# A change to a kernel

A Trainium2 kernel in raw Bass. Each change is traced through the code before it is run; then its result is given, and at the end why.

## The inputs

From the reference program:

~~~python
D_MODEL = 1024
BATCH = 1
SEQ = 1024
DEPTH = 2
DEC_BATCH = 8
DEC_SEQ = 8
PAST_LEN = 8192
PAGE_SIZE = 128
N_EVEN = (DEPTH + 1) // 2
N_ODD = DEPTH // 2
HEAD_DIM = 64
SB_HEADS = 8
SB_WIDTH = SB_HEADS * HEAD_DIM
SB_BLOCK = 128
SSM_WIDTH = D_MODEL // 2
SSM_GROUP = 16
SSM_GROUPS = SSM_WIDTH // SSM_GROUP
SSM_STATE = 64
DIL_PATTERNS = ((128, 1), (512, 4), (2048, 16))
DIL_HEADS = 4
DIL_WIDTH = DIL_HEADS * HEAD_DIM
DIL_BLOCK = 128
ML_HEADS = 4
ML_HEAD_DIM = 128
ML_WIDTH = ML_HEADS * ML_HEAD_DIM
ML_CHUNK = 64
D_FF = 4 * D_MODEL
ROPE_THETA = 10000.0
LN_EPS = 1e-5
DN_ALPHA = (2 * DEPTH) ** 0.25
DN_BETA = (8 * DEPTH) ** -0.25
EVEN_IN = 3 * SB_WIDTH + SSM_WIDTH
EVEN_OUT = SB_WIDTH + SSM_WIDTH
ODD_IN = 3 * len(DIL_PATTERNS) * DIL_WIDTH + 4 * ML_WIDTH + 2 * ML_HEADS
ODD_OUT = DIL_WIDTH + ML_WIDTH
kernel_name = "hybrid_sb_s5_dilated_mlstm_step"
~~~

The reference program's inputs, by name, type and shape:

~~~text
x_prompt: float32 [1, 1024, 1024]
x_sample: float32 [8, 8, 1024]
cache_sb_kv: float32 [1, 640, 128, 2, 8, 64]
state_ssm: float32 [1, 8, 2, 32, 64]
cache_dil0_kv: float32 [1, 8, 128, 2, 4, 64]
cache_dil1_kv: float32 [1, 8, 512, 2, 4, 64]
cache_dil2_kv: float32 [1, 8, 2048, 2, 4, 64]
state_mlstm_c: float32 [1, 8, 4, 128, 128]
state_mlstm_n: float32 [1, 8, 4, 128]
state_mlstm_m: float32 [1, 8, 4]
page_table: int32 [8, 64]
w_in_even: float32 [1, 1024, 2048]
w_out_even: float32 [1, 1024, 1024]
sb_bias: float32 [1, 8]
ssm_lambda_re: float32 [1, 32, 64]
ssm_lambda_im: float32 [1, 32, 64]
ssm_log_dt: float32 [1, 32]
ssm_b_re: float32 [1, 32, 64, 16]
ssm_b_im: float32 [1, 32, 64, 16]
ssm_c_re: float32 [1, 32, 16, 64]
ssm_c_im: float32 [1, 32, 16, 64]
ssm_d: float32 [1, 32, 16]
ssm_w_glu: float32 [1, 512, 512]
w_in_odd: float32 [1, 1024, 4360]
w_out_odd: float32 [1, 768, 1024]
mlstm_b_if: float32 [1, 2, 4]
ln_mix_g: float32 [2, 1024]
ln_mix_b: float32 [2, 1024]
ln_ffn_g: float32 [2, 1024]
ln_ffn_b: float32 [2, 1024]
ffn_w1: float32 [2, 1024, 4096]
ffn_w2: float32 [2, 4096, 1024]
~~~

## The kernel

This version passes the check below. Parts that the changes do not touch are left out, as marked.

~~~python
from contextlib import ExitStack
import numpy as np
import concourse.bass as bass
import concourse.mybir as mybir
F32 = mybir.dt.float32
I32 = mybir.dt.int32
F32R = mybir.dt.float32r
ALU = mybir.AluOpType
ACT = mybir.ActivationFunctionType
AX = mybir.AxisListType
P = 128
SEQ = 1024
DB, DS = 8, 8
NSMP = DB * DS
NT = SEQ + NSMP
D = 1024
KD = D // P
# ... lines 18 to 29 left out
def next_left(nc):
    return (nc._sbuf_addr_for_side("left") + 31) // 32 * 32
class Kernel:
    def __init__(self, nc, io, ctx):
        self.nc, self.io, self.ctx = nc, io, ctx
        self.ident = ctx.enter_context(nc.sbuf_tensor("ident", [P, P], F32))
        self.eps = ctx.enter_context(nc.sbuf_tensor("eps", [P, 1], F32))
        self.sems, self.late = [], []
        self.x = self.xT = None
        self.x_given = [io["x_prompt"][0, t * P:(t + 1) * P, :] for t in range(TT - 1)] + [io["x_sample"].rearrange("b s d -> (b s) d")]
# ... lines 40 to 44 left out
        self.xT = ctx.enter_context(self.nc.sbuf_tensor(name, [P, KD, NT], F32))
    def high_xT(self, name):
        return self.nc.alloc_sbuf_tensor_at(name, [P, KD, NT], F32R, offset=self.xT_at)
    def sem(self, name):
        self.sems.append(self.nc.alloc_semaphore(name))
        return self.sems[-1]
    def late_sem(self, name, value):
        sem = self.nc.alloc_semaphore(name)
# ... lines 53 to 58 left out
class HighWeights:
    def __init__(self, raw_at, first, second):
        self.raw_at, self.pieces = raw_at, (first, second)
    def part(self, k):
        half = self.pieces[0].shape[1]
        return self.pieces[k // half][:, k % half, :]
class Ahead:
    def __init__(self, K, name, shape, source, side="right", at=None):
        self.K, self.source, self.ctx = K, source, ExitStack()
        if at is None:
            self.w = self.ctx.enter_context(K.nc.sbuf_tensor(name, shape, F32, side=side))
        else:
            self.w = K.nc.alloc_sbuf_tensor_at(name, shape, F32, offset=at)
        self.ready = K.nc.alloc_semaphore(name + "_ld")
# ... lines 73 to 75 left out
    def close(self):
        self.ctx.close()
        self.K.sems.append(self.ready)
# ... lines 79 to 83 left out
    def __init__(self, eng, sem, base=0):
        self.eng, self.sem, self.n, self.base = eng, sem, 0, base
# ... lines 86 to 94 left out
    nc, io = K.nc, K.io
# ... lines 96 to 99 left out
        sb = lambda name, shape, dt=F32: ctx.enter_context(nc.sbuf_tensor("pe_" + name, shape, dt))
# ... lines 101 to 107 left out
        raw_at, high_at = [base, base + half, qT_at, uT_at], [base + 2 * half, base + 3 * half, qT_at + half, uT_at + half]
        raw, wL, wH = ([at(f"{n}{i}", places[i], dt) for i in range(4)] for n, places, dt in (("raw", raw_at, F32), ("wl", raw_at, F32R), ("wh", high_at, F32R)))
        kn, pad = sb("kn", [P, 2, 512]), sb("pad", [P, NTP - NT])
        banks = [ctx.enter_context(nc.psum_tensor(f"pe_b{i}", [P, 512], F32)) for i in range(NB)]
        turn_b = [ctx.enter_context(nc.psum_tensor(f"pe_t{i}", [P, 4, P], F32)) for i in range(2)]
        x_loaded, w_loaded = [K.sem(f"pe_x{i}") for i in range(RING)], [K.sem(f"pe_w{i}") for i in range(4)]
        ident_loaded, turned, x_high, x_low, padded = (K.sem("pe_" + n) for n in ("id", "trn", "xh", "xl", "pad"))
        w_high, w_low, done, v_stored, const_set = (K.sem("pe_" + n) for n in ("wh", "wl", "done", "vst", "const"))
# ... lines 116 to 121 left out
        units = [(s, "v", t, 0, HALF) for t in range(TT) for s in range(2)]
# ... lines 123 to 143 left out
        def high_tile(a, t):
            r = rows_of(t)
            for h in range(2):
                a.wait_ge(turned, 2 * t + h + 1)
                a.activation(xH[:, 4 * h:4 * h + 4, t * P:t * P + r], turn_b[h][:, :, 0:r], ACT.Copy).then_inc(x_high, 1)
        def low_tile(v, t):
            r = rows_of(t)
            for h in range(2):
                f, cols = slice(4 * h, 4 * h + 4), slice(t * P, t * P + r)
                v.wait_ge(x_high, 2 * t + h + 1)
                v.tensor_tensor(xL[:, f, cols], turn_b[h][:, :, 0:r], xH[:, f, cols].bitcast(F32), ALU.subtract).then_inc(x_low, 1)
# ... lines 155 to 298 left out
    def __init__(self, K, ctx):
        self.K = K
        sb = lambda name, shape, dt=F32: ctx.enter_context(K.nc.sbuf_tensor("si_" + name, shape, dt, side="right"))
        self.table = sb("table", [1, DB * NPAGES], I32)
        self.bias, self.mask = sb("bias", [P, 1]), sb("mask", [P, 2, 4, NSMP])
        self.hmask, self.sel = sb("hmask", [P, 2, P]), sb("sel", [P, 4, 2 * DS])
        self.table_loaded, self.loaded, self.cleared = K.sem("si_tab"), K.sem("si_ld"), K.sem("si_clr")
        self.kv_loaded = [[K.sem(f"si_kv{i}_{b}") for b in range(2)] for i in range(SLOTS)]
        self.cache = K.io["cache_sb_kv"][0].rearrange("n (p r) c h d -> n p r (c h d)", r=2)
        self.kv = []
# ... lines 309 to 316 left out
        io = self.K.io
# ... lines 318 to 351 left out
def stick_both(K, T, I, factors):
    nc, io = K.nc, K.io
    blocks = prompt_blocks()
    NB, NU, CH = len(blocks), 2 * len(blocks), PIECE * P
    with ExitStack() as ctx:
        sb = lambda name, shape, dt=F32: ctx.enter_context(nc.sbuf_tensor("ss_" + name, shape, dt))
        newacc = sb("newacc", [P, 4, P])
        places = [next_left(nc)]
# ... lines 360 to 367 left out
        kv, kv_loaded, bias, mask, hmask, sel = I.kv, I.kv_loaded, I.bias, I.mask, I.hmask, I.sel
# ... lines 369 to 385 left out
        to = ctx.enter_context(nc.psum_tensor("ss_to", [P, 512], F32))
        op = to[:, CH:CH + P]
        S = {n: K.sem("ss_" + n) for n in (
            "set", "qbd", "zn", "dve", "wn", "wnt", "wntc", "pvn", "newacc", "k_turned", "logits",
            "share", "kept", "summed", "weights", "w_turned", "wT_ready", "pv_done", "om", "sel", "out", "znc", "nkept", "nsh")}
# ... lines 391 to 570 left out
                def weigh(g):
                    v.wait_ge(S["share"], g + 1)
                    if g >= 1:
                        v.wait_ge(S["w_turned"], g)
                    v.tensor_tensor(w[:, :, :, :], z[:, :].rearrange("p (a q r) -> p r q a", a=2, r=2),
                                    left[:, g % 2, 1:2 * PAGE + 1].rearrange("p (a q r) -> p r q a", a=2, r=2), ALU.mult).then_inc(S["weights"], 1)
# ... lines 577 to 803 left out
GELU_A, GELU_B = 0.044715, 2 * (2 / np.pi) ** 0.5
LC = DS
NCH = SEQ // LC
NC = NCH + DB
QUARTER = 4
LAGS = [(0, 3), (3, 3), (6, 2)]
class SpaceInputs:
    def __init__(self, K, ctx):
        self.K = K
        sb = lambda name, shape: ctx.enter_context(K.nc.sbuf_tensor("s5i_" + name, shape, F32, side="right"))
        self.lam, self.ldt, self.ssm_d = sb("lam", [P, 2, SJ]), sb("ldt", [P, SJ]), sb("d", [P, 4])
        self.bn = sb("bn", [P, 2, SJ, SC])
        self.loaded = K.nc.alloc_semaphore("s5i_ld")
    LOADS = 7
    def load(self, sp):
        io, ld = self.K.io, self.loaded
        flat = lambda n: io[n][0].rearrange("g p -> (g p)").rearrange("(j p) -> p j", p=P)
        with self.K.nc.allow_non_contiguous_dma(reason="small"):
# ... lines 822 to 829 left out
class SpaceFactors:
    def __init__(self, K, I, ctx):
        self.K, self.I = K, I
        sb = lambda name, shape: ctx.enter_context(K.nc.sbuf_tensor("s5f_" + name, shape, F32, side="right"))
        self.cf, self.pw = sb("cf", [P, 24, SJ]), sb("pw", [P, 2, LC + 1, SJ])
        self.bb, self.tmpb = sb("bb", [P, 2, SJ, SC]), sb("tmpb", [P, SJ, SC])
        self.m8 = self.cf[:, 3, :]
        self.dt_set, self.lrdt_set, self.mag_set, self.red_set, self.trig_set, self.own = (
            K.sem("s5f_" + n) for n in ("dt", "lrdt", "mag", "red", "trig", "own"))
        self.pad_own, self.pad_zero = K.sem("s5f_pad"), K.sem("s5f_pz")
        self.c_loaded, self.h0_loaded = K.nc.alloc_semaphore("s5f_cld"), K.nc.alloc_semaphore("s5f_h0ld")
# ... lines 841 to 845 left out
        io = self.K.io
        with self.K.nc.allow_non_contiguous_dma(reason="small"):
# ... lines 848 to 889 left out
        a.activation(m8, lrdt, ACT.Exp, scale=float(LC)).then_inc(self.mag_set, 1)
# ... lines 891 to 895 left out
    def vector(self, v):
# ... lines 897 to 902 left out
        tt = lambda o, x, y, op: step(v.tensor_tensor(o, x, y, op))
# ... lines 904 to 974 left out
        while m < NCH:
            nj = min(SJ, QUARTER * NCH // m)
            for j in range(0, SJ, nj):
# ... lines 978 to 987 left out
                tt(E[:, 1, js, m:2 * m], ta, tb_, ALU.add)
                yield
            m *= 2
def state_space(K, T, I, F):
    nc, io = K.nc, K.io
    uT = T["uT"]
    K.sems.extend([I.loaded, F.c_loaded, F.h0_loaded])
    with ExitStack() as ctx:
# ... lines 996 to 1007 stand in the diff
        tiny = F.tmpb[:, :, :].rearrange("p j c -> p (j c)").rearrange("p (r j b) -> p r j b", r=2, j=SJ)
        CA = x_flat[:, 0:2 * LC * SJ * 2 * SC].rearrange("p (r t j c) -> p r t j c", r=2, t=LC, j=SJ)
        ring = K.x[:, TT - 1, :].rearrange("p (a n) -> p a n", a=2)
        h0n, cn = F.h0n, F.cn
        outs = work[0:2 * DB, 0, 0:SJ * P].rearrange("p (j s) -> p j s", j=SJ)
        X = flat2(T["kT"][:, :, :]).rearrange("p (r j k) -> p r j k", r=2, j=SJ)
        H = flat2(T["v"][:, :, :])[:, 0:2 * SJ * NC].rearrange("p (r j k) -> p r j k", r=2, j=SJ)
        W = LC * SJ * SC
# ... lines 1016 to 1020 left out
        banks = [ctx.enter_context(nc.psum_tensor(f"s5_b{i}", [P, 512], F32)) for i in range(8)]
        xb, kb, tb = banks[0:4], banks[4:6], banks[6:8]
        y_set = [banks[4:7], banks[0:3]]
        S = {n: K.sem("s5_" + n) for n in ("padz", "kz", "caz", "own",
                                           "cturn", "cS", "hturn", "h0", "wturn", "bT", "kd", "KT", "xd", "xc", "cat", "ca",
                                           "tapped", "rin", "pin", "scan", "pback", "Hset", "Hn", "yd", "yc", "lastr", "fin", "fturn", "osem", "sto")}
        pw, m8, E = F.pw, F.m8, F.E
        halves = [(SS * a, slice(SC * a, SC * a + SC)) for a in range(2)]
        with nc.Block() as block:
            @block.sync
            def _(sp):
                sp.wait_ge(S["tapped"], 1)
                sp.dma_start(wg[:, :, :], io["ssm_w_glu"][0].rearrange("(k p) n -> p k n", p=P)).then_inc(wg_loaded, 16)
                sp.wait_ge(S["osem"], 5)
# ... lines 1035 to 1049 left out
            def _(a):
# ... lines 1051 to 1055 left out
                for r in range(2):
                    a.wait_ge(S["cturn"], r + 1)
                    for lo, cols in halves:
                        src = tb[r][lo:lo + SS, :].rearrange("p (j c) -> p j c", c=2 * SC)[:, :, cols]
                        for dst in (cS[lo:lo + SS, r], cpad[lo:lo + SS, r, :, cols]):
                            a.activation(dst, src, ACT.Copy, scale=1.0 if r == 0 else -1.0).then_inc(S["cS"], 1)
# ... lines 1062 to 1064 left out
                a.activation(h0[:, 1], src[:, 1], ACT.Copy, scale=-1.0).then_inc(S["h0"], 1)
# ... lines 1066 to 1078 left out
                for q in range(4):
                    a.wait_ge(S["xd"], q + 1)
                    for jj in range(4):
# ... lines 1082 to 1090 stand in the diff
                step = Chain(v, own)
                tt = lambda o, x, y, op: step(v.tensor_tensor(o, x, y, op))
                ts = lambda o, x, s1, s2, o1, o2=None: step(v.tensor_scalar(o, x, s1, s2, o1, o2) if o2 is not None else v.tensor_scalar(o, x, s1, None, o1))
# ... lines 1094 to 1096 left out
                def output_weights():
                    ap1 = lambda r: pw[:, r, 1:LC + 1, :].unsqueeze(3).to_broadcast([P, LC, SJ, SC])
# ... lines 1099 to 1111 left out
                def forward(q):
# ... lines 1113 to 1134 left out
                def back(q):
# ... lines 1136 to 1148 left out
                def keep(q):
                    u = by_chunk(uT, q)
                    for n, (t0, nt) in enumerate(LAGS):
                        v.wait_ge(S["yd"], 3 * q + n + 1)
                        v.scalar_tensor_tensor(u[:, t0:t0 + nt, :], u[:, t0:t0 + nt, :], I.ssm_d[:, q:q + 1],
                                               y_set[q % 2][n][:, 0:nt * NC].rearrange("p (t k) -> p t k", k=NC),
                                               ALU.mult, ALU.add).then_inc(S["yc"], 1)
                def sample_finals():
                    wide8 = lambda r: pw[:, r, LC, :].unsqueeze(2).to_broadcast([P, SJ, DB])
                    xs = lambda r: X[:, r, :, NCH:NC]
# ... lines 1159 to 1161 left out
                    tt(b_, h0[:, 1], wide8(1), ALU.mult)
                    tt(a_, a_, b_, ALU.add)
                    tt(finals[:, :, :, 0], a_, xs(0), ALU.add)
                    beside(v.tensor_tensor(a_, h0[:, 0], wide8(1), ALU.mult))
                    tt(b_, h0[:, 1], wide8(0), ALU.mult)
# ... lines 1167 to 1182 stand in the diff
                for r in range(2):
                    for q in range(4):
                        mm = pe.transpose(tb[r][:, q * P:(q + 1) * P], cn[:, r, q].rearrange("p a b -> p (a b)"), K.ident[:, :])
# ... lines 1186 to 1208 left out
                tokens = lambda q: by_chunk(uT, q)
# ... lines 1210 to 1220 left out
                def taps(q):
                    if q == 1:
                        pe.wait_ge(S["xc"], 16)
                    if q >= 2:
                        pe.wait_ge(S["yc"], 3 * (q - 1))
                    pe.wait_ge(S["KT"], 8)
                    pe.wait_ge(S["cS"], 8)
                    for n, (t0, nt) in enumerate(LAGS):
                        for lag in range(t0 + nt):
                            t = max(lag, t0)
                            mm = pe.matmul(y_set[q % 2][n][:, (t - t0) * NC:nt * NC], KT[:, lag, q, :], tokens(q)[:, t - lag:t0 + nt - lag, :],
                                      start=(lag == 0), stop=False, skip_group_check=True)
                    return mm
                def outputs(q):
                    pe.wait_ge(S["Hn"], q + 1)
                    pe.wait_ge(S["ca"], 1)
                    for n, (t0, nt) in enumerate(LAGS):
                        for t in range(nt):
                            for r in range(2):
                                for jj in range(4):
                                    lo = 2 * SC * jj
                                    mm = pe.matmul(y_set[q % 2][n][lo:lo + 2 * SC, t * NC:(t + 1) * NC], CA[:, r, t0 + t, 4 * q + jj, :],
                                                   H[:, r, 4 * q + jj, :], start=False, stop=(t == nt - 1 and r == 1), skip_group_check=True)
                        mm.then_inc(S["yd"], 1)
                for q in range(4):
                    states(q)
                taps(0)
                taps(1)
# ... lines 1249 to 1280 stand in the diff
        places = lambda x, s: x[:, tokens(s)].rearrange("p (t k) -> p t k", k=NC)
        with nc.Block() as block:
            @block.sync
            def _(sp):
                sp.wait_ge(T["stored"], 48)
                ahead.start(sp)
            @block.vector
# ... lines 1288 to 1338 stand in the diff
        gb, given_gb = sb("gb", [P, 2, D]), sb("ggb", [P, 2, D]) if given else None
        stats, agg, std, rstd = sb("stats", [P, TT, 2, 6]), sb("agg", [P, TT, 2]), sb("std", [P, TT]), sb("rstd", [P, TT])
        out_b = ahead.banks
# ... lines 1342 to 1348 stand in the diff
        centred, scaled, normed, turned, high, split = (K.sem(f"{tag}_{n}") for n in ("cen", "scl", "nrm", "trn", "high", "low"))
        with nc.Block() as block:
            @block.sync
            def _(sp):
                def load(t):
                    sp.dma_start(K.x[0:rows_of(t), t, :], residual[t]).then_inc(x_loaded[t], 16)
                load(0)
                if given:
                    for n in range(2):
                        sp.dma_start(given_gb[:, n, :], given[n].partition_broadcast(P)).then_inc(given_loaded, 16)
                sp.dma_start(gb[:, 0, :], gain.partition_broadcast(P)).then_inc(gb_loaded, 16)
                sp.dma_start(gb[:, 1, :], bias.partition_broadcast(P)).then_inc(gb_loaded, 16)
# ... lines 1361 to 1367 left out
            def _(pe):
                def project(t):
                    r = rows_of(t)
                    for c in range(2):
                        u = 2 * t + c
                        if u >= 4:
# ... lines 1374 to 1386 stand in the diff
                        mm.then_inc(done, 1)
                def turn(t):
                    r = rows_of(t)
# ... lines 1390 to 1398 left out
                if high_w is None:
                    pe.wait_ge(weights.ready, 16)
                def early(u):
# ... lines 1402 to 1404 left out
                    unit_of_up(pe, out_b[(u + 2) % 4], u, ahead.high, ahead.low, high_part, low).then_inc(ahead.early, 1)
                for t in range(TT + LAG):
# ... lines 1407 to 1410 left out
                    if t == TT - 1:
                        pe.wait_ge(ahead.low_set, 1)
# ... lines 1413 to 1418 left out
            def _(v):
                step = Chain(v, steps)
                def add(t):
# ... lines 1422 to 1428 left out
                    for c in range(2):
                        cols = slice(c * 512, (c + 1) * 512)
                        v.wait_ge(done, 2 * t + c + 1)
# ... lines 1432 to 1450 left out
                def split_low(t):
                    r = rows_of(t)
                    for h in range(2):
                        v.wait_ge(high, 2 * t + h + 1)
                        f, cols = slice(4 * h, 4 * h + 4), slice(t * P, t * P + r)
                        v.tensor_tensor(low[:, f, cols], turn_b[(2 * t + h) % 4][:, :, 0:r], high_part[:, f, cols].bitcast(F32),
# ... lines 1457 to 1471 stand in the diff
                for t in range(TT + LAG):
                    if high_w and t + 2 < TT:
                        low_tile(t + 2)
# ... lines 1475 to 1490 left out
            @block.scalar
            def _(a):
                def high_tile(t):
# ... lines 1494 to 1503 stand in the diff
                    if high_w and t + 2 < TT:
                        high_tile(t + 2)
                    if t < TT:
                        r = rows_of(t)
                        a.wait_ge(agg_ready, t + 1)
                        a.activation(std[0:r, t:t + 1], agg[0:r, t, 1:2], ACT.Sqrt, bias=K.eps[0:r, :]).then_inc(std_ready, 1)
                    if t >= LAG:
                        s = t - LAG
                        r = rows_of(s)
                        for h in range(2):
                            u = 2 * s + h
                            a.wait_ge(turned, u + 1)
                            if h == 0:
                                a.wait_ge(done, 2 * s + 2)
                            a.activation(high_part[:, 4 * h:4 * h + 4, s * P:s * P + r], turn_b[u % 4][:, :, 0:r], ACT.Copy).then_inc(high, 1)
                    if t == 5:
                        ahead.set_high(a)
FC = 256
# ... lines 1522 to 1526 left out
def unit_of_up(pe, bank, u, w_high, w_low, xH, xL):
    (n0, nn), fs = THIRDS[u // KF], slice(u % KF * P, (u % KF + 1) * P)
    for k in range(KD):
        x_high, x_low = xH[:, k, n0:n0 + nn], xL[:, k, n0:n0 + nn]
# ... lines 1531 to 1533 left out
def feed_forward(K, tag, layer, xH, xL, first_w1, gain, bias, rows, behind=None):
    nc, io = K.nc, K.io
# ... lines 1536 to 1539 left out
    HSLOTS = 3
    with ExitStack() as ctx:
        sb = lambda name, shape, dt=F32: ctx.enter_context(nc.sbuf_tensor(f"{tag}_{name}", shape, dt))
        raw, loaded = first_w1.w, first_w1.ready
# ... lines 1544 to 1570 left out
        AFTER, PAIR = 3, NFC - 2
# ... lines 1572 to 1595 left out
        with nc.Block() as block:
# ... lines 1597 to 1635 left out
            def _(pe):
# ... lines 1637 to 1650 left out
                def go_down(i, c):
# ... lines 1652 to 1654 left out
                    for u in range(DOWN):
                        ts, cs = slice(u // 2 * P, (u // 2 + 1) * P), slice(u % 2 * 512, (u % 2 + 1) * 512)
# ... lines 1657 to 1664 left out
                def part_of_sum(u, s):
                    high_w, low_w = ((w2h, w2l), (last_w2h, last_w2l))[s]
                    ts, cs = slice(u // 2 * P, (u // 2 + 1) * P), slice(u % 2 * 512, (u % 2 + 1) * 512)
# ... lines 1668 to 1670 left out
                    for k in range(KF):
                        if u < DOWN - 2:
                            out, high, low = bank[:, :], hh[:, s, k, ts], hl[:, s, k, ts]
                        else:
                            out, high, low = bank[0:NSMP, :], hh[:, s, k, SEQ:NT], hh[:, s, k, NT:NTP]
# ... lines 1676 to 1928 left out
    def __init__(self, K, G, g, weights, wh, wl, xh, xl, first_xh, first_xl):
        at = lambda name, shape, offset: K.nc.alloc_sbuf_tensor_at(f"db{g}_{name}", shape, F32R, offset=offset)
        self.K, self.g, self.weights = K, g, weights
        self.wh, self.wl = at("wh", [P, KD, 2 * DW], wh), at("wl", [P, KD, 2 * DW], wl)
        self.xh, self.xl = ([at(f"{n}{i}", [P, KD, P], places[i]) for i in range(2)] for n, places in (("xh", xh), ("xl", xl)))
        self.first_xh, self.first_xl = at("xhf", [P, KD, P], first_xh), at("xlf", [P, KD, P], first_xl)
        self.x_high, self.x_split = (K.nc.alloc_semaphore(f"db{g}_{n}") for n in ("xh", "xs"))
    def count_pieces(self):
        self.w_high, self.w_split = (self.K.sem(f"db{self.g}_{n}") for n in ("wh", "ws"))
# ... lines 1938 to 1943 left out
    def high_tile(self, a, t):
        r = rows_of(t)
        a.activation(self.high(t)[:, :, 0:r], self.given(t), ACT.Copy).then_inc(self.x_high, 1)
    def low_tile(self, v, t):
        r = rows_of(t)
        v.wait_ge(self.x_high, t + 1)
        v.tensor_tensor(self.low(t)[:, :, 0:r], self.given(t), self.high(t)[:, :, 0:r].bitcast(F32), ALU.subtract).then_inc(self.x_split, 1)
    def high_piece(self, a, k):
        a.wait_ge(self.weights.ready, 16)
        a.activation(self.wh[:, k, :], self.weights.w[:, k, :], ACT.Copy).then_inc(self.w_high, 1)
    def low_piece(self, v, k):
        v.wait_ge(self.w_high, k + 1)
        v.tensor_tensor(self.wl[:, k, :], self.weights.w[:, k, :], self.wh[:, k, :].bitcast(F32), ALU.subtract).then_inc(self.w_split, 1)
    def close(self):
        self.K.sems.extend([self.x_high, self.x_split])
class FirstGroup:
    def __init__(self, K, G, weights, ahead, second):
        self.K, self.G, self.weights, self.ahead, self.second = K, G, weights, ahead, second
# ... lines 1962 to 1978 left out
        K, G, nc = self.K, self.G, self.K.nc
# ... lines 1980 to 1983 left out
        raw = G["dead_at"]
        self.w, self.wl, self.wh = self.weights.w, at("wl", [P, KD, 2 * DW], raw, F32R), at("wh", [P, KD, 2 * DW], raw + 4 * tile, F32R)
        self.xh = [at(f"xh{i}", [P, KD, P], offset, F32R) for i, offset in enumerate((raw + 8 * tile, places["w2"]))]
# ... lines 1987 to 2025 left out
        r, xh, xl = rows_of(t), self.xh[t % 2], self.xl[t % 2]
# ... lines 2027 to 2037 left out
        r, xh, xl = rows_of(t), self.xh[t % 2], self.xl[t % 2]
# ... lines 2039 to 2070 left out
    def low_tile(self, v, t):
        r = rows_of(t)
        v.wait_ge(self.x_high, t + 1)
        v.tensor_tensor(self.xl[t % 2][:, :, 0:r], self.given(t), self.xh[t % 2][:, :, 0:r].bitcast(F32), ALU.subtract).then_inc(self.x_split, 1)
# ... lines 2075 to 2112 left out
    def high_tile(self, a, t):
        r = rows_of(t)
        if t >= 2:
            a.wait_ge(self.v_done, t - 1)
        a.activation(self.xh[t % 2][:, :, 0:r], self.given(t), ACT.Copy).then_inc(self.x_high, 1)
# ... lines 2118 to 2139 left out
def dilated_both(K, G, g, weights, ahead, own, following, first):
    nc, io = K.nc, K.io
# ... lines 2142 to 2147 left out
    before = [tile_tokens(g - 1, t).start >= tile_step(g - 1) for t in range(NTL)]
    with ExitStack() as ctx:
        sb = lambda name, shape: ctx.enter_context(nc.sbuf_tensor(tag + name, shape, F32))
        ps = lambda name, shape: ctx.enter_context(nc.psum_tensor(f"{tag}ps_{name}", shape, F32))
# ... lines 2152 to 2159 left out
        wh, wl = own.wh, own.wl
# ... lines 2161 to 2177 left out
        x_split, w_split = own.x_split, own.w_split
# ... lines 2179 to 2401 left out
                def high_tile(t):
                    if t >= 2:
                        a.wait_ge(v_done, t - 1)
                    own.high_tile(a, t)
# ... lines 2406 to 2440 left out
        mm = pe.matmul(bank[:, 0:nn], w[:, k, at:at + P], xT[:, k, n0:n0 + nn], start=(k == 0), stop=(k == KD - 1))
# ... lines 2442 to 2444 left out
    nc, io = K.nc, K.io
# ... lines 2446 to 2453 left out
        sb = lambda name, shape: ctx.enter_context(nc.sbuf_tensor(tag + name, shape, F32))
# ... lines 2455 to 2460 left out
        banks = [ps(f"r{i}", [P, 512]) for i in range(4)]
# ... lines 2462 to 2470 left out
        gs, before, end_m, ends, one, m_out, wo = (row(n, [MH, NSMP]) for n in ("gs", "bf", "em", "ends", "one", "mo", "wo"))
# ... lines 2472 to 2714 left out
def dilated_combine(K, tag, oT, lse, cT, slices, beside=None):
    nc, io = K.nc, K.io
    ntok = cT.shape[2]
    with ExitStack() as ctx:
        sb = lambda name, shape: ctx.enter_context(nc.sbuf_tensor(tag + name, shape, F32))
        mx, sel, t = sb("mx", [DILH, ntok]), sb("sel", [P, 2, P]), sb("t", [P, 512])
        ex, w = [sb(f"e{g}", [DILH, ntok]) for g in range(3)], sb("w", [P, ntok])
        banks = [ctx.enter_context(nc.psum_tensor(f"{tag}b{i}", [P, 512], F32)) for i in range(6)]
        ld, dv, e_, wr, br, us, centred, summed, logs, normed = (
            K.sem(tag + n) for n in ("ld", "dv", "e", "wr", "br", "us", "cen", "sum", "log", "nrm"))
        units = [(pair, n0, nn) for n0, nn in slices for pair in range(2)]
        NS, tokens = len(slices), lambda s: slice(slices[s][0], slices[s][0] + slices[s][1])
# ... lines 2727 to 2828 left out
def mlstm_project(K, G, first_slab):
    nc, io = K.nc, K.io
# ... lines 2831 to 2834 left out
    NS = len(SLABS)
# ... lines 2836 to 2851 left out
    NB = 4
# ... lines 2853 to 3195 left out
def mlstm_states(K, G, ahead):
# ... lines 3197 to 3207 left out
    with ExitStack() as ctx:
# ... lines 3209 to 3228 left out
        bank = lambda name, shape: ctx.enter_context(nc.psum_tensor(name, shape, F32))
# ... lines 3230 to 3247 left out
        with nc.Block() as block:
# ... lines 3249 to 3258 left out
                def keep(h):
                    sp.wait_ge(co, 2 * (h + 1))
                    sp.dma_start(io["mlstm_c_sample"][0, :, h].rearrange("b v k -> v b k"), scs[:, h % 2]).then_inc(st[h % 2], 16)
# ... lines 3262 to 3447 left out
            def _(v):
# ... lines 3449 to 3478 left out
                def outputs(u):
# ... lines 3480 to 3630 left out
def program(nc, io):
    with ExitStack() as ctx:
        K = Kernel(nc, io, ctx)
        with ExitStack() as even:
            uT = even.enter_context(nc.sbuf_tensor("uT", [P, 4, NT], F32, side="right"))
            uT_at = nc._sbuf_addr_for_side("right")
# ... lines 3637 to 3641 left out
            with ExitStack() as attn:
                T = {"uT": uT}
                T["kT"] = attn.enter_context(nc.sbuf_tensor("kT", [P, 4, NT], F32, side="right"))
                T["v"] = attn.enter_context(nc.sbuf_tensor("v_sb", [P, TT, 512], F32, side="right"))
                with ExitStack() as split:
                    T["qT"] = split.enter_context(nc.sbuf_tensor("qT", [P, 4, NT], F32, side="right"))
# ... lines 3648 to 3654 left out
                K.next_stage()
                state_space(K, T, space, factors)
            sample.close()
# ... lines 3658 to 3671 stand in the diff
        G = {"dead_at": dead_at, "top_at": top, "qs_at": top - 3 * 4 * DW}
        for i, (name, shape) in enumerate((("qs", [NSMP, DW]), ("qks", [P, 4, NSMP]), ("vds", [NSMP, DW]))):
            G[name] = [nc.alloc_sbuf_tensor_at(f"{name}{g}", shape, F32, offset=top - (3 * i + g + 1) * 4 * DW) for g in range(3)]
        kept_bytes, group_bytes = 4 * (NT + TT * 4 * MH + MH * NE), 4 * KD * 2 * DW
        G["oT_at"] = dead_at + kept_bytes
# ... lines 3677 to 3755 left out
        high, low = K.high_xT("xH1"), layer.enter_context(nc.sbuf_tensor("xL1", [P, KD, NT], F32R))
        w1 = first_w1(K, 1)
        with ExitStack() as split:
            high_w = HighWeights(po1_at, *(split.enter_context(nc.sbuf_tensor(f"po1_wh{i}", [P, 3, D], F32R)) for i in range(2)))
# ... lines 3760 to 3766 left out
class FirstChunk(Ahead):
    def __init__(self, K, layer):
        super().__init__(K, f"w1_{layer}", [P, KD * FC], K.io["ffn_w1"][layer].rearrange("(k p) n -> p k n", p=P)[:, :, 0:FC], side="left")
        self.high_at = next_left(K.nc)
        self.high = self.ctx.enter_context(K.nc.sbuf_tensor(f"w1h_{layer}", [P, KD, FC], F32R, side="left"))
        self.low_at = next_left(K.nc)
        self.low = self.ctx.enter_context(K.nc.sbuf_tensor(f"w1l_{layer}", [P, KD, FC], F32R, side="left"))
        self.high_set, self.low_set, self.early = K.sem(f"w1h_{layer}"), K.sem(f"w1l_{layer}"), K.sem(f"w1e_{layer}")
        self.banks = [self.ctx.enter_context(K.nc.psum_tensor(f"up{layer}_{i}", [P, 512], F32)) for i in range(4)]
        self.next_source = K.io["ffn_w1"][layer].rearrange("(k p) n -> p k n", p=P)[:, :, FC:2 * FC]
    def second(self, sp):
# ... lines 3778 to 3870 left out
~~~

## The check

Each version is built for the chip and then run in the instruction-level simulator with its race detector on. The run must end, and the outputs must be finite and agree with the reference within bounds. A version can fail by a data race, a semaphore race, a deadlock, NaN or inf, wrong values, a read of memory that it has not written, or a refusal by the build. The simulator fills memory that was never written with NaN and refuses most reads of bytes that still belong to an earlier tile.

## Change 1, to the kernel above

~~~diff
--- before.py
+++ after.py
@@ -996,12 +996,17 @@
         sb = lambda name, shape, dt=F32: ctx.enter_context(nc.sbuf_tensor("s5_" + name, shape, dt))
         flat2 = lambda t: t.rearrange("p a b -> p (a b)")
         x_flat = flat2(K.x[:, :, :])
+        gate_at = next_left(nc)
         cS, cpad = sb("cS", [P, 2, SJ, SC]), sb("cpad", [P, 2, SJ, 2 * SC])
         bT = sb("bT", [P, 2, LC, 4, P])
         wg_at = next_left(nc)
         KT = sb("KT", [P, LC, 4, P])
         wg = T["wg"] = nc.alloc_sbuf_tensor_at("gp_wg", [P, 4, 512], F32, offset=wg_at)
         wg_loaded = T["wg_loaded"] = K.sem("gp_ld")
+        sq, y = T["sq"], T["y"] = [nc.alloc_sbuf_tensor_at("gp_" + n, [P, 4, NT], F32, offset=gate_at + 16 * NT * i) for i, n in enumerate(("sq", "y"))]
+        assert gate_at + 32 * NT <= wg_at
+        cubic, sig, gelu = (K.sem("s5_" + n) for n in ("cub", "sig", "gelu"))
+        T["gelu"] = cubic, sig, gelu
         work = sb("work", [P, 2, LC * SJ * SC])
         h0, last, finals = sb("h0", [P, 2, SJ, DB]), sb("last", [P, 2, SJ]), sb("finals", [P, SJ, DB, 2])
         outp = KT[0:SJ, LC // 2, 0:2, :]
@@ -1082,9 +1087,15 @@
                         a.activation(X[:, :, 4 * q + jj, :], xb[jj][:, 0:2 * NC].rearrange("p (r k) -> p r k", r=2), ACT.Copy).then_inc(S["xc"], 1)
                 a.wait_ge(S["fturn"], 1)
                 a.activation(outp[:, :, :], banks[7][0:SJ, 0:2 * P].rearrange("p (r s) -> p r s", r=2), ACT.Copy).then_inc(S["osem"], 1)
+                def sigmoid(q):
+                    a.wait_ge(cubic, q + 1)
+                    a.activation(sq[:, q, :], sq[:, q, :], ACT.Sigmoid, scale=float(GELU_A * GELU_B)).then_inc(sig, 1)
+                sigmoid(0)
+                sigmoid(1)
                 for q in range(4):
                     a.wait_ge(S["fturn"], 2 + q)
                     a.activation(outs[:, 4 * q:4 * q + 4, :], banks[3 if q % 2 else 7][0:2 * DB, :].rearrange("p (j s) -> p j s", j=4), ACT.Copy).then_inc(S["osem"], 1)
+                sigmoid(2)
             @block.vector
             def _(v):
                 own = S["own"]
@@ -1167,16 +1178,32 @@
                     tt(a_, a_, b_, ALU.subtract)
                     tt(finals[:, :, :, 1], a_, xs(1), ALU.add)
                     v.sem_inc(S["fin"], 1)
+                def take(q):
+                    tt(sq[:, q, :], uT[:, q, :], uT[:, q, :], ALU.mult)
+                    v.scalar_tensor_tensor(sq[:, q, :], sq[:, q, :], 1 / GELU_A, uT[:, q, :], ALU.add, ALU.mult).then_inc(cubic, 1)
+                def weigh(q):
+                    v.wait_ge(sig, q + 1)
+                    v.tensor_tensor(y[:, q, :], uT[:, q, :], sq[:, q, :], ALU.mult).then_inc(gelu, 1)
                 output_weights()
-                for q in range(4):
+                for q in range(3):
                     forward(q)
-                    if 1 <= q < 3:
-                        keep(q - 1)
                     back(q)
+                keep(0)
+                forward(3)
+                back(3)
                 v.sem_inc(S["lastr"], 1)
+                keep(1)
+                v.wait_ge(S["yc"], 6)
                 sample_finals()
+                take(0)
+                take(1)
+                weigh(0)
+                weigh(1)
                 keep(2)
+                v.wait_ge(S["yc"], 9)
+                take(2)
                 keep(3)
+                weigh(2)
             @block.tensor
             def _(pe):
                 pe.wait_ge(F.c_loaded, 64)
@@ -1249,32 +1276,48 @@
                 outputs(0)
                 taps(2)
                 outputs(1)
-                taps(3).then_inc(S["tapped"], 1)
-                outputs(2)
                 pe.wait_ge(S["lastr"], 1)
                 for r in range(2):
                     mm = pe.transpose(banks[7][0:SJ, r * P:(r + 1) * P], last[:, r, :], K.ident[:, :])
                 mm.then_inc(S["fturn"], 1)
+                taps(3).then_inc(S["tapped"], 1)
                 pe.wait_ge(S["fin"], 1)
                 for q in range(4):
-                    if q % 2 == 0:
-                        pe.wait_ge(S["osem"], 1 + q)
-                    elif q >= 3:
-                        pe.wait_ge(S["osem"], q)
+                    if q == 2:
+                        outputs(2)
+                    if q != 1:
+                        pe.wait_ge(S["osem"], max(q, 1))
                     for jj in range(4):
                         mm = pe.transpose(banks[3 if q % 2 else 7][0:2 * DB, jj * P:(jj + 1) * P],
                                           finals[:, 4 * q + jj].rearrange("p b r -> p (b r)"), K.ident[:, :])
                     mm.then_inc(S["fturn"], 1)
                 outputs(3)
-def gate_and_project(K, T, ahead):
+class EarlySplit:
+    KS = 4
+    def __init__(self, K, ahead, high_at, low_at):
+        nc = K.nc
+        self.raw = ahead
+        self.high = nc.alloc_sbuf_tensor_at("po0_whe", [P, self.KS, D], F32R, offset=high_at)
+        self.low = nc.alloc_sbuf_tensor_at("po0_wle", [P, 8, D], F32R, offset=low_at)
+        self.w_high, self.w_split = K.sem("po0_ewh"), K.sem("po0_ews")
+        self.pieces = [(k, slice(512 * c, 512 * c + 512)) for c in range(2) for k in range(self.KS)]
+    def high_piece(self, a, n):
+        k, cs = self.pieces[n]
+        a.wait_ge(self.raw.ready, 16)
+        a.activation(self.high[:, k, cs], self.raw.w[:, k, cs], ACT.Copy).then_inc(self.w_high, 1)
+    def low_piece(self, v, n):
+        k, cs = self.pieces[n]
+        v.wait_ge(self.w_high, n + 1)
+        v.tensor_tensor(self.low[:, k, cs], self.raw.w[:, k, cs], self.high[:, k, cs].bitcast(F32), ALU.subtract).then_inc(self.w_split, 1)
+def gate_and_project(K, T, ahead, early):
     nc, io = K.nc, K.io
-    GATES = [(0, 1), (1, 2), (3, 3), (6, 2)]
+    GATES = [(0, 3), (3, 3), (6, 2)]
     NG = len(GATES)
     with ExitStack() as ctx:
-        sb = lambda name, shape: ctx.enter_context(nc.sbuf_tensor("gp_" + name, shape, F32))
-        wg, sq, y = T["wg"], sb("sq", [P, 4, NT]), sb("y", [P, 4, NT])
+        wg, sq, y = T["wg"], T["sq"], T["y"]
         banks = [ctx.enter_context(nc.psum_tensor(f"gp_b{i}", [P, 512], F32)) for i in range(8)]
-        cubic, sig, gelu, done, gates, fin = (K.sem("gp_" + n) for n in ("cub", "sig", "gelu", "done", "gate", "fin"))
+        cubic, sig, gelu = T["gelu"]
+        done, gates, fin = (K.sem("gp_" + n) for n in ("done", "gate", "fin"))
         units = [(s, f) for s in range(NG) for f in range(4)]
         uT = T["uT"]
         tokens = lambda s: slice(GATES[s][0] * NC, (GATES[s][0] + GATES[s][1]) * NC)
@@ -1288,51 +1331,62 @@
             def _(v):
                 step = Chain(v, K.sem("gp_dv"))
                 def take(s):
-                    g, c = uT[:, :, tokens(s)], sq[:, :, tokens(s)]
+                    g, c = uT[:, 3, tokens(s)], sq[:, 3, tokens(s)]
                     step(v.tensor_tensor(c, g, g, ALU.mult))
                     v.scalar_tensor_tensor(c, c, 1 / GELU_A, g, ALU.add, ALU.mult).then_inc(cubic, 1)
                 def weigh(s):
-                    v.wait_ge(sig, s + 1)
-                    v.tensor_tensor(y[:, :, tokens(s)], uT[:, :, tokens(s)], sq[:, :, tokens(s)], ALU.mult).then_inc(gelu, 1)
-                def close(s):
-                    for f in range(4):
-                        v.wait_ge(gates, 4 * s + f + 1)
-                        out = K.xT[:, 4 + f, :].rearrange("p (k t) -> p t k", t=LC)[:, GATES[s][0]:GATES[s][0] + GATES[s][1], :]
-                        v.tensor_tensor(out, places(y[:, f, :], s), places(sq[:, f, :], s), ALU.mult).then_inc(fin, 1)
-                take(0)
-                take(1)
+                    v.wait_ge(sig, 3 + s + 1)
+                    v.tensor_tensor(y[:, 3, tokens(s)], uT[:, 3, tokens(s)], sq[:, 3, tokens(s)], ALU.mult).then_inc(gelu, 1)
+                def close(s, f):
+                    v.wait_ge(gates, 4 * s + f + 1)
+                    out = K.xT[:, 4 + f, :].rearrange("p (k t) -> p t k", t=LC)[:, GATES[s][0]:GATES[s][0] + GATES[s][1], :]
+                    v.tensor_tensor(out, places(y[:, f, :], s), places(sq[:, f, :], s), ALU.mult).then_inc(fin, 1)
+                for s in range(NG):
+                    take(s)
                 for s in range(NG):
                     weigh(s)
-                    if s + 2 < NG:
-                        take(s + 2)
                 for s in range(NG):
-                    close(s)
+                    for f in range(4):
+                        close(s, f)
+                        if s >= 1:
+                            early.low_piece(v, 4 * (s - 1) + f)
             @block.scalar
             def _(a):
                 for s in range(NG):
-                    a.wait_ge(cubic, s + 1)
-                    c = sq[:, :, tokens(s)]
+                    a.wait_ge(cubic, 3 + s + 1)
+                    c = sq[:, 3, tokens(s)]
                     a.activation(c, c, ACT.Sigmoid, scale=float(GELU_A * GELU_B)).then_inc(sig, 1)
                 for i, (s, f) in enumerate(units):
+                    if s >= 1:
+                        early.high_piece(a, i - 4)
                     a.wait_ge(done, i + 1)
                     if f == 0:
-                        a.wait_ge(gelu, s + 1)
+                        a.wait_ge(gelu, 3 + s + 1)
                     a.activation(sq[:, f, tokens(s)], banks[i % 8][:, 0:GATES[s][1] * NC], ACT.Sigmoid).then_inc(gates, 1)
             @block.tensor
             def _(pe):
                 pe.wait_ge(T["wg_loaded"], 16)
+                pe.wait_ge(gelu, 3)
+                def product(i, k):
+                    s, f = units[i]
+                    return pe.matmul(banks[i % 8][:, 0:GATES[s][1] * NC], wg[:, k, f * P:(f + 1) * P], y[:, k, tokens(s)],
+                                     start=(k == 0), stop=(k == 3))
+                for i in range(4):
+                    for k in range(3):
+                        product(i, k)
                 for i, (s, f) in enumerate(units):
                     if f == 0:
-                        pe.wait_ge(gelu, s + 1)
+                        pe.wait_ge(gelu, 3 + s + 1)
                     if i >= 8:
                         pe.wait_ge(gates, i - 7)
-                    for k in range(4):
-                        mm = pe.matmul(banks[i % 8][:, 0:GATES[s][1] * NC], wg[:, k, f * P:(f + 1) * P], y[:, k, tokens(s)],
-                                       start=(k == 0), stop=(k == 3))
+                    for k in range(0 if s else 3, 4):
+                        mm = product(i, k)
                     mm.then_inc(done, 1)
-def project_and_norm(K, tag, weights, kt, residual, gain, bias, high_part, low, ahead, given=None, high_w=None):
+def project_and_norm(K, tag, weights, kt, residual, gain, bias, high_part, low, ahead, given=None, high_w=None, presplit=None):
     nc, io = K.nc, K.io
     LAG = 2
+    k0 = presplit.KS if presplit else 0
+    kl = kt - k0
     with ExitStack() as ctx:
         sb = lambda name, shape: ctx.enter_context(nc.sbuf_tensor(f"{tag}_{name}", shape, F32))
         w = weights.w
@@ -1342,7 +1396,8 @@
         turn_b = [ctx.enter_context(nc.psum_tensor(f"{tag}_t{i}", [P, 4, P], F32)) for i in range(4)]
         if high_w:
             low_w = nc.alloc_sbuf_tensor_at(tag + "_wl", [P, kt, D], F32R, offset=high_w.raw_at)
-        x_high, x_split, w_high, w_split = (K.sem(f"{tag}_{n}") for n in ("xh", "xs", "wh", "ws"))
+        x_high, x_split = (K.sem(f"{tag}_{n}") for n in ("xh", "xs"))
+        w_high, w_split = (presplit.w_high, presplit.w_split) if presplit else (K.sem(f"{tag}_{n}") for n in ("wh", "ws"))
         given_loaded = K.sem(f"{tag}_gg")
         x_loaded = [K.sem(f"{tag}_x{t}") for t in range(TT)]
         gb_loaded, done, added, steps, agg_ready, std_ready = (K.sem(f"{tag}_{n}") for n in ("gb", "dn", "ad", "dve", "agg", "std"))
@@ -1374,13 +1429,17 @@
                             pe.wait_ge(added, u - 3)
                         ts, cs = slice(t * P, t * P + r), slice(c * 512, (c + 1) * 512)
                         if high_w and c == 0:
-                            pe.wait_ge(x_split, t + 1)
+                            pe.wait_ge(x_split, t + 1 if t == 0 else t + 2)
+                            if presplit and t == 0:
+                                pe.wait_ge(w_split, 2 * k0)
                         for k in range(kt):
+                            if high_w and t == 0 and c == 0 and k == kt // 2:
+                                pe.wait_ge(x_split, 2)
                             if high_w is None:
                                 mm = pe.matmul(out_b[u % 4][0:r, :], K.xT[:, k, ts], w[:, k, cs], start=(k == 0), stop=(k == kt - 1))
                                 continue
-                            if t == 0:
-                                pe.wait_ge(w_split, c * kt + k + 1)
+                            if t == 0 and k >= k0:
+                                pe.wait_ge(w_split, 2 * k0 + c * kl + k - k0 + 1)
                             parts = (low[:, k, ts], high_w.part(k)[:, cs]), (high_part[:, k, ts], high_w.part(k)[:, cs]), (low[:, k, ts], low_w[:, k, cs])
                             for n, (x, wk) in enumerate(parts):
                                 mm = pe.matmul(out_b[u % 4][0:r, :], x, wk, start=(k == 0 and n == 0), stop=(k == kt - 1 and n == 2))
@@ -1457,15 +1516,20 @@
                                         ALU.subtract).then_inc(split, 1)
                 def low_tile(t):
                     ts = slice(t * P, t * P + rows_of(t))
-                    v.wait_ge(x_high, t + 1)
+                    v.wait_ge(x_high, t + 2)
                     v.tensor_tensor(high_part[:, 0:kt, ts], K.xT[:, 0:kt, ts], low[:, 0:kt, ts].bitcast(F32), ALU.subtract).then_inc(x_split, 1)
+                def low_half(i):
+                    ks = slice(i * kt // 2, (i + 1) * kt // 2)
+                    v.wait_ge(x_high, i + 1)
+                    v.tensor_tensor(high_part[:, ks, 0:P], K.xT[:, ks, 0:P], low[:, ks, 0:P].bitcast(F32), ALU.subtract).then_inc(x_split, 1)
                 def low_weights(c):
-                    for k in range(kt):
+                    for k in range(k0, kt):
                         cs = slice(c * 512, (c + 1) * 512)
-                        v.wait_ge(w_high, c * kt + k + 1)
+                        v.wait_ge(w_high, 2 * k0 + c * kl + k - k0 + 1)
                         v.tensor_tensor(low_w[:, k, cs], w[:, k, cs], high_w.part(k)[:, cs].bitcast(F32), ALU.subtract).then_inc(w_split, 1)
                 if high_w:
-                    low_tile(0)
+                    low_half(0)
+                    low_half(1)
                     low_weights(0)
                     low_weights(1)
                     low_tile(1)
@@ -1494,10 +1558,12 @@
                     ts = slice(t * P, t * P + rows_of(t))
                     a.activation(low[:, 0:kt, ts], K.xT[:, 0:kt, ts], ACT.Copy).then_inc(x_high, 1)
                 if high_w:
-                    high_tile(0)
+                    for i in range(2):
+                        ks = slice(i * kt // 2, (i + 1) * kt // 2)
+                        a.activation(low[:, ks, 0:P], K.xT[:, ks, 0:P], ACT.Copy).then_inc(x_high, 1)
                     a.wait_ge(weights.ready, 16)
                     for c in range(2):
-                        for k in range(kt):
+                        for k in range(k0, kt):
                             a.activation(high_w.part(k)[:, c * 512:(c + 1) * 512], w[:, k, c * 512:(c + 1) * 512], ACT.Copy).then_inc(w_high, 1)
                     high_tile(1)
                 for t in range(TT + LAG):
@@ -3658,14 +3724,16 @@
             made.close()
             weights = Ahead(K, "po0_w", [P, 8, D], io["w_out_even"][0].rearrange("(k p) n -> p k n", p=P))
             po0_at = nc._sbuf_addr_for_side("right")
-            gate_and_project(K, T, weights)
+            dead_at = next_left(nc)
+            early = EarlySplit(K, weights, dead_at + 4 * KD * NT + 3 * 4 * KD * FC, po0_at)
+            gate_and_project(K, T, weights, early)
             ffn = ctx.enter_context(ExitStack())
-            dead_at = next_left(nc)
+            assert dead_at == next_left(nc)
             high, low = K.high_xT("xH0"), ffn.enter_context(nc.sbuf_tensor("xL0", [P, KD, NT], F32R))
             w1 = first_w1(K, 0)
             with nc.sbuf_tensor("po0_wh1", [P, 4, D], F32R) as second:
-                high_w = HighWeights(po0_at, nc.alloc_sbuf_tensor_at("po0_wh0", [P, 4, D], F32R, offset=uT_at), second)
-                project_and_norm(K, "po0", weights, 8, K.x_given, io["ln_mix_g"][0], io["ln_mix_b"][0], high[:, :, :], low[:, :, :], w1, high_w=high_w)
+                high_w = HighWeights(po0_at, second, nc.alloc_sbuf_tensor_at("po0_wh0", [P, 4, D], F32R, offset=uT_at))
+                project_and_norm(K, "po0", weights, 8, K.x_given, io["ln_mix_g"][0], io["ln_mix_b"][0], high[:, :, :], low[:, :, :], w1, high_w=high_w, presplit=early)
             weights.close()
         x_spill = [nc.dram_tensor(f"x_spill{t}", (rows_of(t), D), F32, kind="Internal").ap() for t in range(TT)]
         top = nc._sbuf_addr_for_side("right")
~~~

### Trace

1. The hunks in diff order.
- state_space setup: `sq` and `y` placed at `gate_at`, over cS/cpad/bT; three semaphores; an assert against `wg_at`.
- ACT: sigmoid(0..2) around the outs copies.
- DVE: keep, take and weigh reordered.
- PE: the `last` transposes go before taps(3), and outputs(2) goes between the finals transposes.
- EarlySplit: new high and low views, `w_high`, `w_split`.
- Gate: three slices, only quarter 3 of the gelu, plus early pieces.
- project_and_norm: k0/kl counts and tile 0 in halves.
- program: addresses, and the HighWeights pieces swapped.

2. Bytes at `gate_at`. SJ=16, SC=16, LC=8. cS takes 2048, cpad 4096, bT 2·8·4·128·4=32768, so `wg_at` is +38912. sq is [0,17408) and y [17408,34816); the assert holds. Does anything still read cS, cpad or bT when take(0) writes? DVE passes keep(1), which waits `yd` up to 6, from outputs(1). PE has by then finished states, taps(0..2), and its waits on `cS` 8 and `ca` 1. The Trainium skill page on TensorE states that matmuls complete in program order, so the earlier operand reads are over. Closed.

3. take(q): `tt(...)` goes through Chain, and `v.wait_ge(S["yc"], 6)` covers the in-place writes of uT[:,0] and uT[:,1] by keep; `yc` 9 covers quarter 2. ACT's sigmoid(q) waits `cubic` q+1, and weigh(q) waits `sig` q+1. Each of the three semaphores has one incrementing engine.

4. KT and outp. `outp = KT[0:SJ, LC // 2, 0:2, :]` is now written after `fturn` 1 while taps(3) may run. taps(3) reads KT[:, lag, 3, :]; within lag 4 that is bytes 1536..2047, while outp covers 0..1023. taps(0..2) precede the `last` transposes. wg covers KT bytes 0..8191 (lags 0..3), and outp starts at 8192. The wg DMA waits `tapped`, still on the last matmul of taps(3). No overlap.

5. Order between PE, DVE and ACT, for a cycle.
- PE: outputs(0), taps(2) on `yc` 3, outputs(1), `lastr`, transposes, taps(3) on `yc` 6.
- DVE: three forward/back pairs, keep(0) on `yd` 3, forward(3), back(3), `lastr`, then keep(1) on `yd` 6.
- taps(2) waits only for keep(0), and outputs(1) follows; `lastr` does not need taps(3). Then `yc` 6 arrives and taps(3) runs.
- `fin` follows sample_finals. Finals transposes q=0 (osem 1) and q=1 run, then outputs(2) gives `yd` 9, keep(2) and take(2) go on.
- ACT: osem 1, sigmoid(0), sigmoid(1), fed by take(0) and take(1) with no PE wait. Then outs 0 gives osem 2, outs 1 gives 3.
- PE q=2 waits osem 2, q=3 waits 3; outs 2 and 3 finish, then sigmoid(2) on `cubic` 3. outputs(3) gives `yd` 12, keep(3), weigh(2).
No cycle appears in the printed lines. The bodies of forward and back are left out; the printed parts give them no new wait.

6. PSUM. Bank 7 takes `last`, then q=0 after osem 1, then q=2 after osem 2 (the q=0 copy). Bank 3 takes q=1, whose former xb[3] reads ended with `xc` 16 in taps(1), then q=3 after osem 3. taps(2) stays open in banks 4..6 while taps(3) uses 0..2. taps(3) needs keep(1) to have drained 0..2: `yc` 6. Different banks, so no `first_mm` clears another group's bits.

7. Gate counts. NC=136, so slices are 408, 408 and 272 columns, each within 512. `cubic` starts at 3 and take(s) reaches 4, 5, 6, matching `3 + s + 1`; `sig` and `gelu` likewise. PE preloads k=0..2 for i=0..3 into banks 0..3 after `gelu` 3, then adds k=3 after `gelu` 4 with stop. i=4..7 use banks 4..7; i=8 waits `gates` 1, i=11 waits 4. Does an ACT gate write to sq overtake weigh? f=0 waits `gelu` 4+s, and quarters 0..2 were weighed by `gelu` 3. Sound.

8. Early pieces. i=4..11 gives high pieces 0..7, and 4(s-1)+f gives low pieces 0..7. high_piece n stands on ACT before the activation that raises `gates` for its unit, so DVE's low_piece cannot block it. The low piece overwrites raw in place after `w_high` n+1, the ACT read being over.

9. Address of early.high: dead_at + 34816 + 24576 = +59392. Later xL0 is 8·1088·4=34816 and FirstChunk is three times 8192, so `second` lands at the same address, multiples of 32 throughout. The body of first_w1 is left out; FirstChunk shows three left tensors. The first pieces are written as po0_whe and read as po0_wh1 with the same bytes and layout, [P,4,D]; writes through fp32r views precede the reads.

10. Is early.high free during the gate? wg ends at gate_at+47104. The state_space `work` starts at +55296, so outs occupies up to +63488 and can overlap +59392. Could its output DMA still be reading? The load starts only after `sp.wait_ge(T["stored"], 48)`, and high_piece waits `raw.ready`. The assignment of T["stored"] is left out; the printed order puts the weight load behind it. The hidden sync lines prevent full proof. The new k<4 piece avoids uT, which the gate still reads; k>=4 goes to uT_at only in project.

11. Projection counts. `w_high` and `w_split` enter at 8; PE waits 8, then 9+c·4+(k-4), ending at 16. DVE and ACT loop k=4..7 for both c and match. No next_stage stands between gate and projection. x_high: halves 1 and 2, tile 1 gives 3, matching t+2. PE waits x_split 1, then 2 at k=4, then t+2. For po1 with kt=6, halves are 0:3 and 3:6, k0=0, kl=6; the old `w_high` and `w_split` counts return. DVE writes one half while PE reads the other.

12. Weighing. No count, bank or byte range checked fails. The riskiest new access is ACT's write of po0_whe over old state_space bytes, ordered by `raw.ready` behind `T["stored"]`. Next is outp beside taps(3), disjoint by quarter index. The residual risk is in the hidden lines; the forecast is that the version passes.

Verdict before the run: it passes the check (chance of passing: 83 in 100).

### Result

The version read memory that it had not written, or went out of bounds.

~~~text
RuntimeError: Attempt to read data for sbuf tensor po0_wh1 (id: 94) accessed memory that's potentially conflicting with
  - po0_whe_24548 (line 1300, 
~~~

## Trying a fix

The message refuses a read of `po0_wh1` on bytes that belong to `po0_whe_24548`; its line 1300 is the allocation of `self.high` in `EarlySplit`, and the text is cut after it. `early.high_piece` writes pieces k = 0..3 as `po0_whe` during the gate. The change then passes `second`, a separate tensor `po0_wh1` at the same bytes, as the first piece of `HighWeights`, so `high_w.part(k)` reads bytes which that tensor never wrote. Equal address and layout do not carry ownership over. The low side has the same slip: `early.low_piece` writes `po0_wle`, while tile 0 reads `po0_wl` at `raw_at`. A repair must read both through the tensors that wrote them, while `po0_wh1` keeps the left space reserved. Copying would undo the early split.

~~~diff
--- before.py
+++ after.py
@@ -1396,5 +1396,5 @@
         turn_b = [ctx.enter_context(nc.psum_tensor(f"{tag}_t{i}", [P, 4, P], F32)) for i in range(4)]
         if high_w:
-            low_w = nc.alloc_sbuf_tensor_at(tag + "_wl", [P, kt, D], F32R, offset=high_w.raw_at)
+            low_w = presplit.low if presplit else nc.alloc_sbuf_tensor_at(tag + "_wl", [P, kt, D], F32R, offset=high_w.raw_at)
         x_high, x_split = (K.sem(f"{tag}_{n}") for n in ("xh", "xs"))
         w_high, w_split = (presplit.w_high, presplit.w_split) if presplit else (K.sem(f"{tag}_{n}") for n in ("wh", "ws"))
@@ -3732,6 +3732,6 @@
             high, low = K.high_xT("xH0"), ffn.enter_context(nc.sbuf_tensor("xL0", [P, KD, NT], F32R))
             w1 = first_w1(K, 0)
-            with nc.sbuf_tensor("po0_wh1", [P, 4, D], F32R) as second:
-                high_w = HighWeights(po0_at, second, nc.alloc_sbuf_tensor_at("po0_wh0", [P, 4, D], F32R, offset=uT_at))
+            with nc.sbuf_tensor("po0_wh1", [P, 4, D], F32R):
+                high_w = HighWeights(po0_at, early.high, nc.alloc_sbuf_tensor_at("po0_wh0", [P, 4, D], F32R, offset=uT_at))
                 project_and_norm(K, "po0", weights, 8, K.x_given, io["ln_mix_g"][0], io["ln_mix_b"][0], high[:, :, :], low[:, :, :], w1, high_w=high_w, presplit=early)
             weights.close()
~~~

Pieces 0..3 are now written and read as `po0_whe`, and all eight low pieces as `po0_wle`, whose shape [P, 8, D] covers the later k = 4..7 too. No count, address or space total changes, and `po0_wh1` still keeps other left tensors off those bytes. The remaining risk is a fault that the refused read hid, such as a race on the old `work` bytes or a wrong value in the reordered state space; it weighs little against the traced counts. Chance of passing: 87 in 100.

The patched version passed the check.

The patched version passed the check; it was not run on a chip. It quiets the check while the program does the same as before: the same bytes are written and read in the same order, under other tensor names. The change is kept whole. The `po0_wl` hunk was not tested alone. No printed line asserts that `po0_wh1`, now only a reservation, starts where `early.high` does.

## Why change 1 failed

The rule comes from the stated check, which refuses most reads of bytes that still belong to an earlier tile; ownership goes by tensor. Before the change, `high_w.part(k)` and `low_w` were each both written and read for every k, which protected these lines.

On a chip (not run), PE waits `w_split` 8, each low piece follows its `w_high`, and address and layout agree, so the right values would be read even without the patch.

The trace in hindsight. Step 9 went wrong. It saw that the pieces are "written as po0_whe and read as po0_wh1 with the same bytes and layout" and let that pass because the writes come first. Address and order do not answer the check's question of ownership.

Printed code decided it: `high_piece` writes `self.high`, `HighWeights` receives `second`, and the loops start at `k0`, so no writer of `second` remains.

Step 8 checked the low pieces only against raw. It missed that k = 0 to 3 are written through `po0_wle` and read through `tag + "_wl"`. The final step's "The residual risk is in the hidden lines" was false, since the fault lay in printed lines. The offset +59392 in step 9 and the counts of step 11 hold.

To carry over. When a change moves the writes of some slices into an earlier stage under a new overlapping tensor, check for each slice that the later reader uses the tensor that was written; equal address, layout and order do not satisfy this simulator.
